# A change to a kernel

A Trainium2 kernel in raw Bass. Each change is traced through the code before it is run; then its result is given, and at the end why.

## The inputs

From the reference program:

~~~python
D_MODEL = 1024
BATCH = 1
SEQ = 1024
DEPTH = 2
BLOCK = 128
ROPE_THETA = 500000.0
ROPE_FRACTION = 4
EPS = 1e-6
CONV_CH = 512
CONV_K = 3
DIFF_HEADS = 4
DIFF_DK = 64
DIFF_DV = 128
SWA_Q_HEADS = 16
SWA_KV_HEADS = 4
SWA_HEAD_DIM = 64
SWA_WINDOW = 128
MEM_LEN = 256
XATTN_HEADS = 4
XATTN_HEAD_DIM = 128
N_GROUPS = 4
EXPERTS_PER_GROUP = 8
N_EXPERTS = N_GROUPS * EXPERTS_PER_GROUP
TOP_K = 2
EXPERT_HIDDEN = 512
A_IN = 3 * CONV_CH
DIFF_QK = DIFF_HEADS * 2 * DIFF_DK
B_IN = 2 * DIFF_QK + DIFF_HEADS * DIFF_DV
HYB_IN = A_IN + B_IN
HYB_OUT = CONV_CH + DIFF_HEADS * DIFF_DV
SWA_QW = SWA_Q_HEADS * SWA_HEAD_DIM
SWA_KVW = SWA_KV_HEADS * SWA_HEAD_DIM
SWA_IN = SWA_QW + 2 * SWA_KVW
XATTN_W = XATTN_HEADS * XATTN_HEAD_DIM
kernel_name = "hybrid_conv_diffattn_swa_sink_xmem_hmoe"
_drawn_inputs = setup_inputs
def setup_inputs(seed: int = 0) -> dict:
    key = jax.random.key(seed)
    ks = iter(jax.random.split(key, 32))
    n_even = (DEPTH + 1) // 2
    n_odd = DEPTH // 2
    f32 = jnp.float32
    def nrm(shape, scale):
        return jax.random.normal(next(ks), shape, f32) * scale
    def gain(shape):
        return 1.0 + 0.05 * jax.random.normal(next(ks), shape, f32)
    D = D_MODEL
    return {
        "x": nrm((BATCH, SEQ, D), 1.0),
        "mem": nrm((BATCH, MEM_LEN, D), 1.0),
        "mem_norm": gain((D,)),
        "mem_w_kv": nrm((D, 2 * XATTN_W), D ** -0.5),
        "norm_mix": gain((DEPTH, D)),
        "norm_xattn": gain((DEPTH, D)),
        "norm_ffn": gain((DEPTH, D)),
        "hyb_w_in": nrm((n_even, D, HYB_IN), D ** -0.5),
        "hyb_conv_w": nrm((n_even, CONV_K, CONV_CH), CONV_K ** -0.5),
        "diff_lambda": nrm((n_even, 4, DIFF_DK), 0.1),
        "diff_subln": gain((n_even, DIFF_DV)),
        "hyb_w_out": nrm((n_even, HYB_OUT, D), HYB_OUT ** -0.5),
        "swa_w_qkv": nrm((n_odd, D, SWA_IN), D ** -0.5),
        "swa_b_qkv": nrm((n_odd, SWA_IN), 0.02),
        "swa_sinks": nrm((n_odd, SWA_Q_HEADS), 0.5),
        "swa_w_out": nrm((n_odd, SWA_QW, D), SWA_QW ** -0.5),
        "swa_b_out": nrm((n_odd, D), 0.02),
        "xattn_w_q": nrm((DEPTH, D, XATTN_W), D ** -0.5),
        "xattn_w_o": nrm((DEPTH, XATTN_W, D), XATTN_W ** -0.5),
        "moe_w_group": nrm((DEPTH, D, N_GROUPS), D ** -0.5),
        "moe_b_group": nrm((DEPTH, N_GROUPS), 0.01),
        "moe_w_router": nrm((DEPTH, D, N_EXPERTS), D ** -0.5),
        "moe_b_router": nrm((DEPTH, N_EXPERTS), 0.01),
        "moe_w_gate_up": nrm((DEPTH, N_EXPERTS, D, 2 * EXPERT_HIDDEN), D ** -0.5),
        "moe_w_down": nrm((DEPTH, N_EXPERTS, EXPERT_HIDDEN, D), EXPERT_HIDDEN ** -0.5),
        "final_norm": gain((D,)),
    }
def setup_inputs(seed=0):
    import zlib
    import numpy as np
    out = dict(_drawn_inputs(seed))
    spreads = {}
    factors = {'norm_xattn': 3.13, 'swa_sinks': 5.827, 'moe_b_group': 3.819, 'moe_b_router': 3.401}
    for name, (base, spread) in spreads.items():
        noise = np.random.default_rng([zlib.crc32(name.encode()), seed]).standard_normal(out[name].shape)
        drawn = base * np.exp(spread * noise) if base else spread * noise
        out[name] = __import__('jax').numpy.asarray(drawn.astype(out[name].dtype))
    for name, factor in factors.items():
        out[name] = (out[name] * factor).astype(out[name].dtype)
    return out
~~~

## The kernel

This version passes the check below. Parts that the changes do not touch are left out, as marked.

~~~python
import math
from collections import namedtuple
from contextlib import ExitStack
import concourse.bass as bass
from concourse import mybir
P = 128
ALU = mybir.AluOpType
ACT = mybir.ActivationFunctionType
# ... lines 9 to 14 stand in the diff
S = 1024
KD = D // P
NB = S // P
# ... lines 18 to 49 left out
def build(nc, x, mem, mem_norm, mem_w_kv, norm_mix, norm_xattn, norm_ffn, hyb_w_in, hyb_conv_w,
# ... lines 51 to 54 left out
    with ctx:
# ... lines 56 to 64 left out
        def loop_sem(name, credit):
            s = sem(name)
            credits.append((s, credit))
            return s
        def give_credits(sp):
            for s, credit in credits:
                sp.sem_inc(s, credit)
# ... lines 72 to 80 left out
        prob = sb("prob", [P, 2048])
        probT = sb("probT", [P, 1024])
        qk = sb("qk", [P, 3, S])
        raw = sb("raw", [P, S])
        tmp = sb("tmp", [P, S])
# ... lines 86 to 89 left out
        ident = sb("ident", [P, P])
# ... lines 91 to 93 left out
        ident_b = sb("ident_b", [P, P], BF16)
        tri_b = sb("tri_b", [P, P], BF16)
        ones_b = sb("ones_b", [P, P], BF16)
        mask_b = sb("mask_b", [P, 2, P], BF16)
# ... lines 98 to 110 left out
        nmax = sb("nmax", [P, 2, 4])
        psum_ = sb("psum_", [P, 2, 4])
        rsum = sb("rsum", [P, 2, 4])
        ratio = sb("ratio", [P, 2])
        rows_l = raw[:, 512:640].bitcast(U32)
        rows_s = raw[:, 640:704].bitcast(U32)
        home_l = raw[:, 704:736].bitcast(U32)
        home_s = raw[:, 736:768].bitcast(U32)
        wgt = sb("wgt", [P, 2, NB])
        tile_e = raw[:, 128:128 + NTT].bitcast(I32)
# ... lines 121 to 125 left out
        pairs = [ctx.enter_context(nc.psum_tensor(f"pair{i}", [P, 1024], F32)) for i in range(3)]
        A, B, C = (t[:, :] for t in pairs)
# ... lines 128 to 143 left out
        def setup():
            cast_done = sem("constants_cast")
            lam1, lam2, lam3, lam4 = (sem(f"lambda_step{i}") for i in range(4))
            lraw = raw[:, 0:512].rearrange("p (a b) -> p a b", a=4)
            with nc.Block(no_gpsimd_drain=True) as block:
                @block.sync
                def _(sp):
                    small = [
                        (ident[:], constants[:, C_ID:C_ID + P]), (rot[:], constants[:, C_R:C_R + P]),
                        (iota[:], constants[:, C_IOTA:C_IOTA + P]),
                        (tok_id[:], constants[:, C_TOK:C_TOK + NB]),
                        (prob[:, 0:384], constants[:, C_TRI:C_TRI + 384]),
                        (vecs[:, :], vectors[:, 0:V_KEEP]),
                        (raw[:, 0:272], vectors[:, V_LAM:V_VB]),
# ... lines 158 to 165 left out
                @block.vector
                def _(dve):
                    dve.wait_ge(s_const, 112)
# ... lines 169 to 175 stand in the diff
                    nc.vector.tensor_tensor(tmp[:, 64:128], raw[:, 128:192], raw[:, 192:256],
                                            ALU.mult).then_inc(lam1, 1)
                    dve.wait_ge(lam1, 1)
                    nc.vector.tensor_reduce(lamv[:, 0:2], tmp[:, 0:128].rearrange("p (a b) -> p a b", a=2),
                                            AX, ALU.add).then_inc(lam2, 1)
                    dve.wait_ge(lam3, 1)
                    nc.vector.tensor_tensor(lamv[:, 0:1], lamv[:, 3:4], lamv[:, 2:3],
                                            ALU.subtract).then_inc(lam4, 1)
# ... lines 184 to 192 left out
                    for row, sign in ((0, 1.0), (1, -1.0)):
                        nc.vector.tensor_scalar(
                            sinks[:, row, :], raw[:, 256:272], sign, None, ALU.mult)
# ... lines 196 to 209 left out
                def _(act):
                    act.wait_ge(lam2, 1)
                    nc.scalar.activation(lamv[:, 2:4], lamv[:, 0:2], ACT.Exp).then_inc(lam3, 1)
# ... lines 213 to 222 left out
        def stream(name, nblk, src, gain, feed, kin=0, w_ready=None, bias=None, dst=hT, rows=False,
# ... lines 224 to 236 left out
            xn = [prob[:, 0:1024], prob[:, 1024:2048]]
# ... lines 238 to 247 left out
            with nc.Block(no_gpsimd_drain=True) as block:
                @block.sync
                def _(sp):
                    if window or rest:
                        give_credits(sp)
                    if bias is not None:
# ... lines 254 to 309 left out
                def _(act):
                    for c in range(nblk):
                        if feed == "load":
                            act.wait_ge((s_x if src is xs else s_mem)[c], 16)
# ... lines 314 to 319 left out
                        if rows:
# ... lines 321 to 323 left out
                            nc.scalar.activation(xq[c % 2].rearrange("p (q c f) -> p c q f", q=4, c=KD),
                                                 src[:, c, :].rearrange("p (c q f) -> p c q f", c=KD, q=4),
                                                 ACT.Copy, scale=rstd[:, c:c + 1]).then_inc(xq_done, 1)
                    if rest:
                        act.wait_ge(tr_done, 2)
                        nc.scalar.activation(dst[:, 4:8, last * P:(last + 1) * P],
                                             C[:, 512:1024].rearrange("p (k n) -> p k n", k=4), ACT.Copy).then_inc(ev_done, 1)
# ... lines 331 to 338 left out
                def _(dve):
# ... lines 340 to 394 left out
                    if feed == "project":
# ... lines 396 to 406 left out
                        nc.vector.tensor_copy(dst[:, 0:4, last * P:(last + 1) * P],
                                              C[:, 0:512].rearrange("p (k n) -> p k n", k=4)).then_inc(ev_done, 1)
# ... lines 409 to 466 left out
        def strassen_stream(name, gain, w_ready, rest, query_weights, bias=None, preload=None, x_ready=None):
# ... lines 468 to 534 left out
            with nc.Block(no_gpsimd_drain=True) as block:
# ... lines 536 to 555 left out
                def _(pool):
                    def token_sums(t):
# ... lines 558 to 566 left out
                        nc.gpsimd.tensor_tensor(a(t, 0, 1), a(t, 0, 1), a(t, 1, 1), ALU.subtract).then_inc(token_sum, 1)
                        nc.gpsimd.tensor_tensor(a(t, 1, 0), a(t, 1, 0), a(t, 0, 0), ALU.subtract).then_inc(token_sum, 1)
# ... lines 569 to 581 left out
                def _(act):
                    act.wait_ge(query_weights, 64)
                    for k in range(KD):
                        nc.scalar.activation(w_q[:, k], w_q[:, k], ACT.Copy, scale=gains[:, gain, k:k + 1]).then_inc(folded, 1)
                    for c in range(NB):
# ... lines 587 to 591 left out
                        if c < NQ:
# ... lines 593 to 595 left out
                            for a in range(2):
                                nc.scalar.activation(
                                    xq[c % 2].rearrange("p (q a) (c f) -> p a c q f", a=2, c=4)[:, a],
                                    xs[:, c, :].rearrange("p (a c q f) -> p a c q f", a=2, c=4, q=4)[:, a],
                                    ACT.Copy, scale=rstd[:, c:c + 1]).then_inc(xq_done, 1)
                    rest_scalar(act)
                @block.vector
                def _(dve):
                    last_add = {}
                    count = [0]
                    def evacuate(c):
                        for h in range(2):
                            dve.wait_ge(tr_done, 2 * (c - NQ) + h + 1)
                            nc.vector.tensor_copy(
                                hT[:, 4 * h:4 * h + 4, c * P:(c + 1) * P],
                                C[:, 512 * h:512 * h + 512].rearrange("p (k n) -> p k n", k=4)).then_inc(ev_done, 1)
# ... lines 612 to 753 left out
        def hybrid():
# ... lines 755 to 760 left out
            rope_step = loop_sem("hyb_rope_step", 8)
# ... lines 762 to 777 left out
            weighed = loop_sem("hyb_pv", 8)
# ... lines 779 to 790 left out
            vv = val[:, :].rearrange("p (n e) -> p n e", n=NB)
# ... lines 792 to 809 left out
            with nc.Block(no_gpsimd_drain=True) as block:
                @block.sync
                def _(sp):
                    give_credits(sp)
                    with sp.Fori(1, 4) as j:
                        for b in range(6):
# ... lines 816 to 823 left out
                            sp.sem_inc(passed, 1)
# ... lines 825 to 834 left out
                def _(pe):
# ... lines 836 to 895 left out
                    def scores(j, n):
                        w = (n + 1) * P
                        pe.wait_ge(exped, j * 16 + 2 * n)
                        for f in range(0, w, 512):
                            f1 = min(w, f + 512)
                            for m in range(2):
                                half = slice(64 * m, 64 * m + 64)
# ... lines 903 to 918 left out
                    def weigh(j, n):
# ... lines 920 to 926 left out
                        ins.then_inc(weighed, 1)
                    def turn_out(j):
# ... lines 929 to 931 left out
                        pe.sem_inc(passed, 1)
# ... lines 933 to 936 left out
                    with pe.Fori(1, 5) as j:
# ... lines 938 to 950 left out
                        pe.wait_ge(rope_step, j * 8 + 8)
# ... lines 952 to 964 left out
                def _(act):
                    def c_chunk(j, i):
                        if i in (0, 3):
                            c0 = CH * (i // 3)
                            act.wait_ge(chunk, j * 11 + i + 1)
                            act.wait_ge(rope_step, j * 8 + 6)
                            nc.scalar.activation(conv[:, c0:c0 + CH], pU[:, 0:CH], ACT.Copy).then_inc(c_copied, 1)
# ... lines 972 to 983 left out
                    with act.Fori(1, 5) as j:
                        act.wait_ge(qk_product, j * 7 + 1)
                        act.wait_ge(gated, j * 4)
                        nc.scalar.activation(raw[:, 0:512], A[:, 0:512], ACT.Copy).then_inc(q_kept, 1)
                        for h in range(2):
                            act.wait_ge(o_turned, j * 2 + h + 1)
                            nc.scalar.activation(
                                yT[:, bass.ds(j + 2, 1), 512 * h:512 * h + 512].rearrange("p a n -> p (a n)"),
                                C[:, 512 * h:512 * h + 512], ACT.Copy, scale=subln[:, 0:1]).then_inc(o_stored, 1)
                        act.wait_ge(v_product, j + 1)
                        nc.scalar.activation(val[:, :], A, ACT.Copy).then_inc(v_copied, 1)
# ... lines 995 to 1000 left out
                        for n in range(NB):
                            act.wait_ge(turned0, j * 8 + n + 1)
                            act.wait_ge(weighed, j * 8 + n)
                            w0 = min((n + 1) * P, 512)
                            nc.scalar.activation(probT[:, 0:w0], C[:, 0:w0], ACT.Copy).then_inc(copied0, 1)
# ... lines 1006 to 1009 left out
                    for h in range(2):
                        act.wait_ge(o_turned, 5 * 2 + h + 1)
                        nc.scalar.activation(yT[:, 7, 512 * h:512 * h + 512], C[:, 512 * h:512 * h + 512],
                                             ACT.Copy, scale=subln[:, 0:1]).then_inc(o_stored, 1)
                @block.gpsimd
                def _(pool):
                    def weight_sums(j):
# ... lines 1017 to 1019 left out
                        nc.gpsimd.tensor_tensor(S3, w11, w21, ALU.subtract).then_inc(weight_sum, 1)
# ... lines 1021 to 1023 left out
                        nc.gpsimd.tensor_tensor(S2, S1, w11, ALU.subtract).then_inc(weight_sum, 1)
                        pool.wait_ge(weight_sum, j * 4 + 3)
                        nc.gpsimd.tensor_tensor(S4, w12, S2, ALU.subtract).then_inc(weight_sum, 1)
# ... lines 1027 to 1029 left out
                    def gate_sums(j):
# ... lines 1031 to 1033 left out
                        nc.gpsimd.tensor_tensor(G3, c11, c21, ALU.subtract).then_inc(gate_sum, 1)
                        pool.wait_ge(gate_sum, j * 4 + 1)
                        nc.gpsimd.tensor_tensor(G1, c21, c22, ALU.add).then_inc(gate_sum, 1)
                        pool.wait_ge(rope_step, j * 8 + 4)
                        pool.wait_ge(gate_sum, j * 4 + 2)
                        nc.gpsimd.tensor_tensor(G2, G1, c11, ALU.subtract).then_inc(gate_sum, 1)
                        pool.wait_ge(gate_sum, j * 4 + 3)
                        nc.gpsimd.tensor_tensor(G4, c12, G2, ALU.subtract).then_inc(gate_sum, 1)
# ... lines 1042 to 1049 left out
                def _(dve):
                    def ub_chunk(j, i, first=True, last=True):
# ... lines 1052 to 1054 left out
                        if i < 6:
# ... lines 1056 to 1069 left out
                            else:
                                dve.wait_ge(chunk_sum, n + 4)
                                nc.vector.tensor_tensor(conv[:, a0], conv[:, a0], low, ALU.add).then_inc(chunk_sum, 1)
                                nc.vector.tensor_tensor(gu[:, a0], gu[:, a0], high, ALU.subtract).then_inc(chunk_sum, 1)
# ... lines 1074 to 1108 left out
                    def combine(j, n):
# ... lines 1110 to 1112 left out
                        nc.vector.reciprocal(rsum[:, 0, 0:2], psum_[:, 0, 0:2]).then_inc(ratio_step, 1)
# ... lines 1114 to 1117 left out
                        nc.vector.scalar_tensor_tensor(prob[:, 0:w], prob[:, 1024:1024 + w], ratio[:, 0:1],
                                                       prob[:, 0:w], ALU.mult, ALU.add).then_inc(combined, 1)
                    nc.vector.tensor_tensor(T3, h22, h12, ALU.subtract).then_inc(row_sum, 1)
                    dve.wait_ge(row_sum, 1)
                    nc.vector.tensor_tensor(T2, T3, h11, ALU.add).then_inc(row_sum, 1)
                    nc.vector.tensor_tensor(T1, h12, h11, ALU.subtract).then_inc(row_sum, 1)
                    dve.wait_ge(row_sum, 3)
                    nc.vector.tensor_tensor(T4, T2, h21, ALU.subtract).then_inc(row_sum, 1)
                    def sum_products(j):
# ... lines 1127 to 1131 left out
                        dve.wait_ge(weighed, j * 8)
# ... lines 1133 to 1141 left out
                        nc.vector.tensor_tensor(raw[:, 0:512], raw[:, 0:512], pU[:, :], ALU.add).then_inc(qk_sum, 1)
                        dve.wait_ge(qk_sum, j * 7 + 3)
                        dve.wait_ge(qk_product, j * 7 + 6)
                        nc.vector.tensor_tensor(raw_k[:, 0:512], raw_k[:, 0:512], pO[:, :],
                                                ALU.subtract).then_inc(qk_sum, 1)
                    def turn_pairs(j, t, src, dst, turned, scale):
                        at = j * 8 + 4 * t
                        dve.sem_inc(passed, 1)
                        nc.vector.stream_shuffle(turned, src, partner).then_inc(rope_step, 1)
                        dve.wait_ge(scored, j * 16)
                        nc.vector.scalar_tensor_tensor(dst, src, scale, rope[:, 0, :], ALU.mult,
                                                       ALU.mult).then_inc(rope_step, 1)
                        dve.wait_ge(rope_step, at + 1)
                        nc.vector.scalar_tensor_tensor(turned, turned, scale, rope[:, 1, :], ALU.mult,
                                                       ALU.mult).then_inc(rope_step, 1)
                        dve.wait_ge(rope_step, at + 3)
                        nc.vector.tensor_tensor(dst, dst, turned, ALU.add).then_inc(rope_step, 1)
                    dve.wait_ge(s_rope, 16)
                    with dve.Fori(1, 5) as j:
# ... lines 1161 to 1165 left out
                        nc.vector.tensor_tensor(raw[:, 512:1024], raw[:, 512:1024], B[:, 0:512],
# ... lines 1167 to 1169 left out
                        turn_pairs(j, 1, raw[:, :], qk[:, 0, :], tmp[:, :], 0.125)
                        for i in range(FIRST):
                            ub_chunk(j, i)
                        dve.wait_ge(rope_step, j * 8 + 8)
# ... lines 1174 to 1176 left out
                        for n in range(NB):
                            w = (n + 1) * P
                            if n > 3:
                                dve.wait_ge(turned1, j * 4 + n - 3)
                                dve.wait_ge(weighed, j * 8 + n)
                                nc.vector.tensor_copy(probT[:, 512:w], C[:, 512:w]).then_inc(copied1, 1)
                            if n + 1 < NB:
                                maxima(j, n + 1)
                            dve.wait_ge(weighed, j * 8 + n + 1)
                            nc.vector.tensor_scalar(ofull[:, n, :], pO[:, 0:P], rsum[:, 0, 0:1], None,
# ... lines 1187 to 1197 left out
                        nc.vector.tensor_reduce(ssum[:, :], osq, AX, ALU.add).then_inc(sub_step, 1)
# ... lines 1199 to 1203 left out
                        nc.vector.tensor_tensor(ofull, ofull, rstd[:, :].unsqueeze(2).broadcast_to([P, NB, P]),
# ... lines 1205 to 1224 left out
        def window_attention():
# ... lines 1226 to 1228 left out
            vb_loaded = sem("win_v_bias_loaded")
            k_doubled = sem("win_k_in_both_halves")
            raw_done = loop_sem("win_raw", 5)
# ... lines 1232 to 1237 stand in the diff
            exped = loop_sem("win_exp", NS)
            sunk_e = loop_sem("win_sink_exp", NS)
            summed = loop_sem("win_sum", NS)
            inverted = loop_sem("win_reciprocal", NS)
# ... lines 1242 to 1247 stand in the diff
            pair_product, pair_sum = sem("win_pair_product"), sem("win_pair_sum")
            pair_kept = sem("win_pair_first_kept")
            row_sum, weight_sum = sem("win_row_sum"), sem("win_weight_sum")
# ... lines 1251 to 1260 left out
            PAIR_BANKS = ((A[:, 0:512], A[:, 512:1024], B[:, 0:512], B[:, 512:1024], C[:, 0:512], C[:, 512:1024], pO[:, :]),
                          (pU[:, :], A[:, 0:512], A[:, 512:1024], B[:, 0:512], B[:, 512:1024], C[:, 0:512], C[:, 512:1024]))
            PAIR_RAW = ((raw[:, :], prob[:, 0:1024]), (probT[:, :], val[:, :]))
            flat = [W[:, 1024 * b:1024 * (b + 1)] for b in range(6)]
# ... lines 1265 to 1276 stand in the diff
                return P if s < 2 else 256
            def at(j, s):
                return j * NS + s + 1
# ... lines 1280 to 1290 left out
            def on_sync(sp):
                def double_keys(j):
                    sp.wait_ge(rope_step, j * 20 + 20)
                    sp.dma_start(Kd[0][64:128, :], Kd[0][0:64, :]).then_inc(k_doubled, 16)
                    sp.dma_start(Kd[1][0:64, :], Kd[1][64:128, :]).then_inc(k_doubled, 16)
                for j, b in [(j, b) for j in (1, 2) for b in range(NBLK)][3:]:
# ... lines 1297 to 1301 left out
                    if b == V_:
                        sp.wait_ge(turned, j * NS)
                        sp.dma_start(vbias, vectors[:, (j - 1) * P + V_VB:j * P + V_VB]
# ... lines 1305 to 1307 left out
            def on_tensor(pe):
# ... lines 1309 to 1316 left out
                            ins = nc.tensor.matmul(place[b][n], slot[b % 3][:, k, :], hT[:, k, 512 * n:512 * n + 512],
                                                   start=(k == 0), stop=(k == KD - 1))
                    ins.then_inc(product[b], 1)
# ... lines 1320 to 1355 stand in the diff
                    s1, s2, s3, s4 = weight_sums_of(u)
                    for i, (w, h) in enumerate(((a11, h11), (s3, T3), (s2, T2), (s1, T1), (a12, h21), (a22, T4), (s4, h22))):
                        if i == 0:
# ... lines 1359 to 1373 left out
                        if i == 6:
                            pe.wait_ge(pair_product, 7 * u + 7)
                            for b in (2 * u, 2 * u + 1):
                                pe.sem_inc(product[b], 1)
# ... lines 1378 to 1384 left out
                            ins = nc.tensor.matmul(A[:, 512 * n:512 * n + 512], win_slot(2, K_)[:, k, :],
                                                   hT[:, k, 512 * n:512 * n + 512], start=(k == 0), stop=(k == KD - 1))
                    ins.then_inc(product[K_], 1)
# ... lines 1388 to 1393 stand in the diff
                        pe.wait_ge(raw_done, j * 5 + 3)
                    else:
                        project_second_half()
# ... lines 1397 to 1403 left out
                                                   slot[V_ % 3][:, k, :], start=(k == 0), stop=(k == KD - 1))
                    ins.then_inc(product[V_], 1)
                    pe.wait_ge(rope_step, j * 20 + 20)
# ... lines 1407 to 1413 stand in the diff
                        if s:
                            weigh(j, s - 1)
                        turn(j, s)
# ... lines 1417 to 1432 stand in the diff
                    nc.scalar.activation(yT[:, bass.ds(4 * (j - 1) + 2 * g, 2), n * P:(n + 1) * P],
                                         oT[s % 2][:, 0:256].rearrange("p (b n) -> p b n", b=2),
                                         ACT.Copy).then_inc(o_stored, 1)
                for j in (1, 2):
                    act.wait_ge(turned, j * NS)
                    if j == 2:
                        for u in range(2):
                            act.wait_ge(pair_product, 7 * u + 1)
                            act.wait_ge(weighed, j * NS)
                            nc.scalar.activation(PAIR_RAW[u][0][:, 0:512], PAIR_BANKS[u][0], ACT.Copy).then_inc(pair_kept, 1)
                    for t in range(5) if j == 1 else (K_,):
                        act.wait_ge(product[t], j + 1)
                        act.wait_ge(rope_step, j * 20 + 4 * t - 2)
                        bias = k_bias[:, bass.ds(j - 1, 1)] if t == K_ else win_bias[:, bass.ds(4 * (j - 1) + t, 1)]
                        for n in range(2):
                            ins = nc.scalar.activation(raw[:, 512 * n:512 * n + 512],
# ... lines 1449 to 1451 left out
                    act.wait_ge(v_added, j + 1)
                    act.wait_ge(rope_step, j * 20 + 20)
                    exps(j, 0)
                    exps(j, 1)
# ... lines 1456 to 1461 stand in the diff
            def on_gpsimd(pool):
                def weight_sums(u):
                    a11, a12, a21, a22 = quarters(u)
# ... lines 1465 to 1467 left out
                    nc.gpsimd.tensor_tensor(s3, a11, a21, ALU.subtract).then_inc(weight_sum, 1)
# ... lines 1469 to 1471 left out
                    nc.gpsimd.tensor_tensor(s2, s1, a11, ALU.subtract).then_inc(weight_sum, 1)
                    pool.wait_ge(weight_sum, 4 * u + 3)
                    nc.gpsimd.tensor_tensor(s4, a12, s2, ALU.subtract).then_inc(weight_sum, 1)
                for j in (1, 2):
                    if j == 2:
# ... lines 1477 to 1493 stand in the diff
                                            sinks[:, 1, bass.ds(8 * (j - 1) + 4 * g, 4)],
                                            ALU.min).then_inc(maxed, 1)
                    dve.wait_ge(maxed, at(j, s))
                    dve.wait_ge(sunk_e, at(j, s - 2))
                    nc.vector.tensor_tensor(sinkx[:, i, :], nmax[:, i, :],
                                            sinks[:, 0, bass.ds(8 * (j - 1) + 4 * g, 4)],
                                            ALU.add).then_inc(sunk, 1)
                def reciprocals(j, s):
# ... lines 1502 to 1508 left out
                    nc.vector.reciprocal(rsum[:, i, :], psum_[:, i, :]).then_inc(inverted, 1)
                def rotate(j, n, t, src):
                    first = j * 20 + 4 * n
                    scale = 1.0 if t == K_ else 0.125
                    parts = [(Kd[0], 0, 64), (Kd[1], 64, 128)] if t == K_ else [(Q[t], 0, P)]
                    dve.wait_ge(rope_step, first)
                    dve.sem_inc(passed, 1)
                    nc.vector.stream_shuffle(tmp[:, :], src, partner).then_inc(rope_step, 1)
# ... lines 1517 to 1520 left out
                    ins.then_inc(rope_step, 1)
                    dve.wait_ge(rope_step, first + 1)
                    nc.vector.scalar_tensor_tensor(tmp[:, :], tmp[:, :], scale, rope[:, 1, :], ALU.mult,
                                                   ALU.mult).then_inc(rope_step, 1)
                    dve.wait_ge(rope_step, first + 3)
                    for dst, lo, hi in parts:
                        ins = nc.vector.tensor_tensor(dst[lo:hi, :], dst[lo:hi, :], tmp[lo:hi, :], ALU.add)
                    ins.then_inc(rope_step, 1)
                def sum_pair(u, last):
# ... lines 1530 to 1541 left out
                    dve.wait_ge(turned, 2 * NS)
                    dve.wait_ge(weighed, 2 * NS)
# ... lines 1544 to 1556 left out
                    nc.vector.scalar_tensor_tensor(qb[:, 0:512], qb[:, 0:512], bb, p4, ALU.add,
                                                   ALU.subtract).then_inc(pair_sum, 1)
                    dve.wait_ge(pair_sum, 7 * u + 6)
                for j in (1, 2):
                    if j == 1:
                        for t in range(5):
                            if t == K_:
                                nc.vector.tensor_tensor(T3, h22, h12, ALU.subtract).then_inc(row_sum, 1)
                                dve.wait_ge(row_sum, 1)
                                nc.vector.tensor_tensor(T2, T3, h11, ALU.add).then_inc(row_sum, 1)
                                nc.vector.tensor_tensor(T1, h12, h11, ALU.subtract).then_inc(row_sum, 1)
                                dve.wait_ge(row_sum, 3)
                                nc.vector.tensor_tensor(T4, T2, h21, ALU.subtract).then_inc(row_sum, 1)
                            dve.wait_ge(raw_done, j * 5 + t + 1)
                            rotate(j, t, t, raw[:, :])
                    else:
# ... lines 1573 to 1578 left out
                        rotate(j, 4, K_, raw[:, :])
                        dve.wait_ge(rope_step, j * 20 + 20)
                    dve.wait_ge(product[V_], j + 1)
                    dve.wait_ge(vb_loaded, j * 16)
                    dve.wait_ge(weighed, j * NS)
                    for n in range(2):
                        ins = nc.vector.tensor_tensor(vv[:, 4 * n:4 * n + 4, :],
                                                      place[2][n].rearrange("p (n e) -> p n e", n=4),
                                                      vbias.unsqueeze(1).broadcast_to([P, 4, P]), ALU.add)
                    ins.then_inc(v_added, 1)
# ... lines 1589 to 1603 stand in the diff
            w_q = xattn_w_q[l].rearrange("(k p) n -> p k n", p=P)
            for h in range(XH):
                sp.dma_start(slot[h], w_q[:, :, h * P:(h + 1) * P]).then_inc(cross_w_loaded[l], 16)
        def cross_attention(l):
# ... lines 1608 to 1618 left out
            weighed = sem(name + "_pv")
# ... lines 1620 to 1624 left out
            osb = [tmp[:, 0:512], tmp[:, 512:1024]]
            PR = [prob[:, 1024 * i:1024 * (i + 1)].rearrange("p (r w) -> p r w", r=4) for i in range(2)]
            SC = [t.rearrange("p (r w) -> p r w", r=4) for t in (A, B)]
# ... lines 1628 to 1635 left out
            def on_tensor(pe, last_transposes, all_added, all_evacuated):
# ... lines 1637 to 1644 left out
                def scores(s):
                    pe.wait_ge(q_ready, s + 1)
                    wait(pe, exped, s - 1)
                    for r in range(4):
                        ins = nc.tensor.matmul(SC[s % 2][:, r, :], Q[s % 4][:, r * P:(r + 1) * P],
                                               memK[:, s // 2, :], start=True, stop=True)
                    ins.then_inc(scored, 1)
                def turn(s):
                    pe.wait_ge(exped, s + 1)
                    for r in range(4):
                        if r % 2 == 0:
                            wait(pe, (copied0, copied1)[r // 2], s)
                        for b in range(MB):
                            ins = nc.tensor.transpose(C[:, (2 * r + b) * P:(2 * r + b + 1) * P],
                                                      PR[s % 2][:, r, b * P:(b + 1) * P], ident[:])
                        if r % 2:
                            ins.then_inc((turned0, turned1)[r // 2], 1)
                def weigh(s):
                    wait(pe, scaled, s)
                    for r in range(4):
                        if r % 2 == 0:
                            pe.wait_ge((copied0, copied1)[r // 2], s + 1)
                        for b in range(MB):
                            ins = nc.tensor.matmul(pO[:, r * P:(r + 1) * P],
                                                   probT[:, (2 * r + b) * P:(2 * r + b + 1) * P],
                                                   memV[:, b, P * (s // 2):P * (s // 2) + P],
                                                   start=(b == 0), stop=(b == MB - 1))
                    ins.then_inc(weighed, 1)
                def turn_out(s):
# ... lines 1674 to 1676 left out
                    for b in range(4):
                        ins = nc.tensor.transpose(pU[:, b * P:(b + 1) * P], osb[s % 2][:, b * P:(b + 1) * P],
                                                  ident[:])
# ... lines 1680 to 1705 left out
            def on_scalar(act):
                def keep_queries(s):
                    act.wait_ge(chunk, s + 1)
                    wait(act, scored, s - 3)
                    nc.scalar.activation(Q[s % 4], pU[:, :], ACT.Copy, scale=float(P) ** -0.5).then_inc(q_ready, 1)
# ... lines 1711 to 1719 left out
                def store(s):
                    act.wait_ge(o_turned, s + 1)
                    nc.scalar.activation(yT[:, s // 2, 512 * (s % 2):512 * (s % 2) + 512], pU[:, :],
                                         ACT.Copy).then_inc(o_stored, 1)
# ... lines 1724 to 1728 left out
                for s in range(NS):
                    act.wait_ge(turned0, s + 1)
                    wait(act, weighed, s)
                    nc.scalar.activation(probT[:, 0:512], C[:, 0:512], ACT.Copy).then_inc(copied0, 1)
# ... lines 1733 to 1739 left out
            def on_vector(dve):
# ... lines 1741 to 1747 left out
                for s in range(NS):
                    dve.wait_ge(exped, s + 1)
                    nc.vector.reciprocal(rsum[:, s % 2, :], psum_[:, s % 2, :]).then_inc(inverted, 1)
                    dve.wait_ge(turned1, s + 1)
                    wait(dve, weighed, s)
                    nc.vector.tensor_copy(probT[:, 512:1024], C[:, 512:1024]).then_inc(copied1, 1)
                    if s + 2 < NS:
                        maxima(s + 2)
                    dve.wait_ge(weighed, s + 1)
# ... lines 1757 to 1776 left out
        class Routing:
            def __init__(self, l, experts):
# ... lines 1779 to 1781 left out
                self.turned = sem(n_ + "_logits")
# ... lines 1783 to 1816 left out
                half = qk[:, :, :].rearrange("p a n -> p (a n)")
# ... lines 1818 to 1860 left out
            def turn_logits(self, pe, h):
# ... lines 1862 to 1865 left out
                ins.then_inc(self.turned, 1)
# ... lines 1867 to 1921 left out
            def prepare(self, dve):
# ... lines 1923 to 1944 left out
                nc.vector.tensor_tensor(self.halves, ident[:, 0:64], ident[:, 64:128], ALU.add).then_inc(self.prepared, 1)
            def scalar(self, act):
                for h in range(2):
                    act.wait_ge(self.logits_done, h + 1)
                    nc.scalar.activation(self.logT[:, 512 * h:512 * h + 512], pU[:, :],
                                         ACT.Copy).then_inc(self.logits_kept, 1)
                act.wait_ge(self.group_exp, 2)
                nc.scalar.activation(self.gexp, self.gexp, ACT.Exp).then_inc(self.group_exp, 1)
                act.wait_ge(self.pair_exp, 1)
                nc.scalar.activation(self.pe2, self.pe2, ACT.Exp).then_inc(self.pair_exp, 1)
# ... lines 1955 to 1971 left out
            def vector(self, dve, rows_stored, all_rows):
# ... lines 1973 to 2011 left out
                def choose(h):
                    b = slice(H * h, H * h + H)
                    dve.wait_ge(self.turned, h + 1)
# ... lines 2015 to 2019 left out
                    nc.vector.tensor_tensor(gexp[:, b, :], glog, bc(gmax[:, b], NG), ALU.subtract).then_inc(self.group_exp, 1)
# ... lines 2021 to 2569 left out
~~~

## The check

Each version is built for the chip and then run in the instruction-level simulator with its race detector on. The run must end, and the outputs must be finite and agree with the reference within bounds. A version can fail by a data race, a semaphore race, a deadlock, NaN or inf, wrong values, a read of memory that it has not written, or a refusal by the build. The simulator fills memory that was never written with NaN and refuses most reads of bytes that still belong to an earlier tile.

## Change 1, to the kernel above

~~~diff
--- before.py
+++ after.py
@@ -9,6 +9,7 @@
 F32 = mybir.dt.float32
 BF16 = mybir.dt.bfloat16
 U32 = mybir.dt.uint32
+U16 = mybir.dt.uint16
 I32 = mybir.dt.int32
 AX = mybir.AxisListType.X
 D = 1024
@@ -169,7 +170,7 @@
                     nc.vector.tensor_copy(ident_b[:], ident[:])
                     nc.vector.tensor_copy(tri_b[:], prob[:, 0:128])
                     nc.vector.tensor_copy(mask_b[:, 1, :], prob[:, 128:256])
-                    nc.vector.tensor_copy(mask_b[:, 0, :], prob[:, 256:384])
+                    nc.vector.tensor_tensor(mask_b[:, 0, :], prob[:, 0:128], ident[:], ALU.add)
                     nc.vector.memset(ones_b[:], 1.0)
                     nc.vector.memset(mhalf[:], -0.5)
                     nc.vector.tensor_tensor(tmp[:, 0:64], raw[:, 0:64], raw[:, 64:128], ALU.mult)
@@ -1232,6 +1233,7 @@
             rope_step = loop_sem("win_rope_step", 20)
             v_added = loop_sem("win_v_added", 1)
             scored = loop_sem("win_scores", NS)
+            picked = loop_sem("win_scores_picked", NS)
             max_step = loop_sem("win_max_step", NS)
             maxed = loop_sem("win_max", NS)
             sunk = loop_sem("win_sink_difference", NS)
@@ -1242,6 +1244,8 @@
             normed = loop_sem("win_normed", NS)
             turned = loop_sem("win_probT_psum", NS)
             copied = loop_sem("win_probT_copied", NS)
+            kept = loop_sem("win_probT_own_half", NS)
+            v_differed = loop_sem("win_v_difference", 1)
             weighed = loop_sem("win_pv", NS)
             o_stored = loop_sem("win_oT_stored", NS)
             passed = sem("win_passed")
@@ -1265,12 +1269,16 @@
             Q = [qk[:, 0, :], qk[:, 1, :], qk[:, 2, :], flat[3]]
             Kd = [flat[4], flat[5]]
             vv = val[:, :].rearrange("p (n e) -> p n e", n=NB)
-            vbias = prob[:, 1024:1152]
-            PR = [t.rearrange("p (r w) -> p r w", r=4) for t in (prob[:, 0:1024], prob[:, 1024:2048], raw[:, :])]
+            vdiff = tmp[:, :].rearrange("p (n e) -> p n e", n=NB)
+            vbias = prob[:, 1536:1664]
+            PR = [prob[:, 512 * i:512 * i + 512].rearrange("p (r w) -> p r w", r=4) for i in range(3)]
             SC = [t.rearrange("p (r w) -> p r w", r=4) for t in (A, B)]
-            cT = C.rearrange("p (r w) -> p r w", r=4)
-            pT = probT[:, :].rearrange("p (r w) -> p r w", r=4)
-            pT_by_half = probT[:, :].rearrange("p (u v w) -> p v u w", u=2, v=2)
+            cT = [C[:, 512 * i:512 * i + 512].rearrange("p (r w) -> p r w", r=4) for i in range(2)]
+            pT = [t.rearrange("p (r w) -> p r w", r=4) for t in (probT[:, :], raw[:, :])]
+            pT_by_half = [t.rearrange("p (u v w) -> p v u w", u=2, v=2) for t in (probT[:, :], raw[:, :])]
+            OWN = slice(P, 2 * P)
+            later = mask_b[:, 1, :].bitcast(U16).unsqueeze(1).broadcast_to([P, 4, P])
+            own_keys = mask_b[:, 0, :].unsqueeze(1).broadcast_to([P, 4, P])
             oT = [pO, pU]
             partner = [i + 8 if i < 8 else i - 8 if i < 16 else i for i in range(32)]
             def width(s):
@@ -1320,36 +1328,36 @@
                 def scores(j, s):
                     n, g, w = s // 2, s % 2, width(s)
                     k0 = (n - 1) * P if n else 0
-                    mask = mask_b[:, :, :].rearrange("p a b -> p (a b)")[:, 256 - w:256]
                     pe.wait_ge(exped, at(j, s - 2))
-                    for u in range(2):
-                        nc.tensor.matmul(SC[s % 2][:, 2 * u:2 * u + 2, 0:w], ident_b[:],
-                                         mask.unsqueeze(1).broadcast_to([P, 2, w]), start=True, stop=False)
+                    if n == 0:
+                        for u in range(2):
+                            nc.tensor.matmul(SC[s % 2][:, 2 * u:2 * u + 2, OWN], ident_b[:],
+                                             mask_b[:, 1, :].unsqueeze(1).broadcast_to([P, 2, P]), start=True, stop=False)
                     for t in range(2):
                         for u in range(2):
                             half = slice(64 * u, 64 * u + 64)
-                            ins = nc.tensor.matmul(SC[s % 2][:, 2 * u + t, 0:w],
+                            ins = nc.tensor.matmul(SC[s % 2][:, 2 * u + t, 2 * P - w:2 * P],
                                                    Q[2 * g + t][half, n * P:(n + 1) * P],
-                                                   Kd[g][half, k0:k0 + w], start=False, stop=(t == 1))
+                                                   Kd[g][half, k0:k0 + w], start=(n > 0), stop=(n > 0 or t == 1))
                     ins.then_inc(scored, 1)
                 def turn(j, s):
                     pe.wait_ge(normed, at(j, s))
-                    pe.wait_ge(copied, at(j, s - 1))
+                    pe.wait_ge(copied, at(j, s - 2))
                     for r in range(4):
-                        for b in range(width(s) // P):
-                            ins = nc.tensor.transpose(cT[:, r, b * P:(b + 1) * P],
-                                                      PR[s % 3][:, r, b * P:(b + 1) * P], ident[:])
+                        ins = nc.tensor.transpose(cT[s % 2][:, r, :], PR[s % 3][:, r, :], ident[:])
                     ins.then_inc(turned, 1)
                 def weigh(j, s):
-                    n, g, nb = s // 2, s % 2, width(s) // P
-                    pe.wait_ge(copied, at(j, s))
+                    n, g = s // 2, s % 2
+                    sides = [(vdiff[:, n, 64 * g:64 * g + 64], OWN, kept)]
+                    if n:
+                        sides.insert(0, (vv[:, n - 1, 64 * g:64 * g + 64], slice(0, P), copied))
                     pe.wait_ge(o_stored, at(j, s - 2))
-                    for b in range(nb):
+                    for values, keys, ready in sides:
+                        pe.wait_ge(ready, at(j, s))
                         for v in range(2):
-                            ins = nc.tensor.matmul(oT[s % 2][64 * v:64 * v + 64, 0:256],
-                                                   vv[:, n - nb + 1 + b, 64 * g:64 * g + 64],
-                                                   pT_by_half[:, v, :, b * P:(b + 1) * P],
-                                                   start=(b == 0), stop=(b == nb - 1))
+                            ins = nc.tensor.matmul(oT[s % 2][64 * v:64 * v + 64, 0:256], values,
+                                                   pT_by_half[s % 2][:, v, :, keys],
+                                                   start=(ready is copied or n == 0), stop=(ready is kept))
                     ins.then_inc(weighed, 1)
                 def project_pair(u):
                     a11, a12, a21, a22 = quarters(u)
@@ -1388,6 +1396,7 @@
                 for j in (1, 2):
                     pe.wait_ge(exped, j * NS)
                     pe.wait_ge(copied, j * NS)
+                    pe.wait_ge(kept, j * NS)
                     if j == 1:
                         for b in range(3, V_):
                             project(j, b)
@@ -1407,7 +1416,7 @@
                     pe.wait_ge(k_doubled, j * 32)
                     scores(j, 0)
                     scores(j, 1)
-                    pe.wait_ge(v_added, j + 1)
+                    pe.wait_ge(v_differed, j + 1)
                     for s in range(NS):
                         if s + 2 < NS:
                             scores(j, s + 2)
@@ -1417,16 +1426,21 @@
                     weigh(j, NS - 1)
             def on_scalar(act):
                 def exps(j, s):
-                    w, i = width(s), s % 2
+                    i = s % 2
                     act.wait_ge(maxed, at(j, s))
                     act.wait_ge(turned, at(j, s - 3))
                     act.wait_ge(inverted, at(j, s - 2))
                     for r in range(4):
-                        ins = nc.scalar.activation(PR[s % 3][:, r, 0:w], SC[i][:, r, 0:w], ACT.Exp,
+                        ins = nc.scalar.activation(PR[s % 3][:, r, :], SC[i][:, r, OWN], ACT.Exp,
                                                    bias=nmax[:, i, r:r + 1], accum_out=psum_[:, i, r:r + 1])
                     ins.then_inc(exped, 1)
                     act.wait_ge(sunk, at(j, s))
                     nc.scalar.activation(sinkx[:, 2 + i, :], sinkx[:, i, :], ACT.Exp).then_inc(sunk_e, 1)
+                def copy_turned(j, s):
+                    act.wait_ge(turned, at(j, s))
+                    act.wait_ge(weighed, at(j, s - 2))
+                    act.wait_ge(kept, at(j, s - 2))
+                    nc.scalar.activation(pT[s % 2][:, :, 0:P], cT[s % 2], ACT.Copy).then_inc(copied, 1)
                 def store(j, s):
                     act.wait_ge(weighed, at(j, s))
                     g, n = s % 2, s // 2
@@ -1456,6 +1470,7 @@
                     for s in range(NS):
                         if s:
                             store(j, s - 1)
+                        copy_turned(j, s)
                         if s + 2 < NS:
                             exps(j, s + 2)
                     store(j, NS - 1)
@@ -1477,17 +1492,22 @@
                         weight_sums(0)
                         weight_sums(1)
                     for s in range(NS):
-                        w, i = width(s), s % 2
+                        i = s % 2
                         pool.wait_ge(inverted, at(j, s))
-                        nc.gpsimd.tensor_tensor(PR[s % 3][:, :, 0:w], PR[s % 3][:, :, 0:w],
-                                                rsum[:, i, :].unsqueeze(2).broadcast_to([P, 4, w]),
+                        nc.gpsimd.tensor_tensor(PR[s % 3], PR[s % 3],
+                                                rsum[:, i, :].unsqueeze(2).broadcast_to([P, 4, P]),
                                                 ALU.mult).then_inc(normed, 1)
             def on_vector(dve):
                 def maxima(j, s):
-                    w, i, g = width(s), s % 2, s % 2
+                    i, g = s % 2, s % 2
                     dve.wait_ge(scored, at(j, s))
+                    if s < 2:
+                        dve.sem_inc(picked, 1)
+                    else:
+                        nc.vector.copy_predicated(SC[i][:, :, OWN], later, SC[i][:, :, 0:P]).then_inc(picked, 1)
+                    dve.wait_ge(picked, at(j, s))
                     dve.wait_ge(exped, at(j, s - 2))
-                    nc.vector.tensor_reduce(nmax[:, i, :], SC[i][:, :, 0:w], AX, ALU.max,
+                    nc.vector.tensor_reduce(nmax[:, i, :], SC[i][:, :, OWN], AX, ALU.max,
                                             negate=True).then_inc(max_step, 1)
                     dve.wait_ge(max_step, at(j, s))
                     nc.vector.tensor_tensor(nmax[:, i, :], nmax[:, i, :],
@@ -1589,15 +1609,20 @@
                     maxima(j, 0)
                     maxima(j, 1)
                     reciprocals(j, 0)
+                    dve.wait_ge(v_added, j + 1)
+                    dve.wait_ge(rope_step, j * 20 + 20)
+                    nc.vector.tensor_copy(vdiff[:, 0, :], vv[:, 0, :])
+                    nc.vector.tensor_tensor(vdiff[:, 1:NB, :], vv[:, 1:NB, :], vv[:, 0:NB - 1, :],
+                                            ALU.subtract).then_inc(v_differed, 1)
                     for s in range(NS):
                         if s + 2 < NS:
                             maxima(j, s + 2)
                         if s + 1 < NS:
                             reciprocals(j, s + 1)
-                        w = width(s)
-                        dve.wait_ge(turned, at(j, s))
-                        dve.wait_ge(weighed, at(j, s - 1))
-                        nc.vector.tensor_copy(pT[:, :, 0:w], cT[:, :, 0:w]).then_inc(copied, 1)
+                        dve.wait_ge(copied, at(j, s))
+                        dve.wait_ge(weighed, at(j, s - 2))
+                        nc.vector.tensor_tensor(pT[s % 2][:, :, OWN], pT[s % 2][:, :, 0:P], own_keys,
+                                                ALU.mult).then_inc(kept, 1)
             return project_block, on_sync, on_gpsimd, on_tensor, on_scalar, on_vector
         cross_w_loaded = [sem(f"cross{l}_w_loaded", keep=True) for l in range(2)]
         def load_cross(sp, l):
~~~

### Trace

**Step 1. The hunks in order.**
- `U16` is added.
- `mask_b[:, 0, :]` becomes the triangle in `prob[:, 0:128]` plus `ident`.
- Three semaphores are added: `picked` and `kept` (credit NS), and `v_differed` (credit 1).
- `PR` becomes three 512-column pieces of `prob`, and `vbias` moves to `prob[:, 1536:1664]`. `vdiff` takes `tmp`. `cT` becomes the two banks of C. `pT` becomes `probT` and `raw`.
- `scores` drops the mask matmul for n > 0. `turn` does four transposes. `weigh` uses two sides.
- PE gains waits on `kept` and `v_differed`.
- ACT gains `copy_turned`, and its `exps` read only OWN. Pool works on 128 columns.
- DVE gains `copy_predicated`, the `vdiff` build and a masked multiply.

**Step 2. Is the arithmetic still a window of 128?** Query row i of block n sees own keys c <= i and previous keys at distance 128 + i - c < 128, so c > i. Those are 128 keys, one per column c. `copy_predicated(SC[i][:, :, OWN], later, SC[i][:, :, 0:P])` puts the previous block's score where `mask_b[:, 1, :]` is nonzero, which is c > i for an additive causal mask. After the transpose the partition is c and the column is i. The output is the sum of p·V_prev over all c, plus p·(V_own - V_prev) where c <= i. `own_keys` must be 1 for partition <= column. A strict upper triangle plus the identity gives that. The constants are left out, so whether the triangle is strict and the mask zeros are +0.0 is not printed. The formula is consistent with strict. For block 0 the mask is still added, exp gives 0 for c > i, and `vdiff[:, 0]` is V itself.

**Step 3. Setup.** `prob` and `ident` are both in the seven loads that `dve.wait_ge(s_const, 112)` covers (7 × 16). The add writes bf16 to SBUF, which is legal. Another reader of the old `mask_b[:, 0]` could sit in hybrid's left-out lines 903 to 918; full causal attention needs only the diagonal mask.

**Step 4. Score matmuls and PSUM bits.** SC is 4 × 256 fp32, so rows 0 and 1 share one bank and rows 2 and 3 the next.
- For n > 0, each row is one matmul with `start=True, stop=True`. Row 1's start clears row 0's bits, but the Trainium skill's PSUM page states that only bits are cleared, not data, and nothing accumulates later.
- For n = 0, the mask matmul writes OWN of both rows with start, and the score matmuls add on `2 * P - w` = 128 to 256, the same columns.
- Row tile u goes to its own bank, so two row tiles never share one.

`SC[:, :, 0:P]` is unwritten for s < 2, and `if s < 2` skips its only read.

**Step 5. Is `copy_predicated` legal?** The PSUM page allows one PSUM tensor input on VectorE. Here the data is in PSUM and the predicate is in SBUF, a bf16 mask viewed as U16 at equal width. The output is fp32 in PSUM, a 4-byte dtype. Source columns 0:128 and destination columns 128:256 do not overlap. The destination is an output whose untouched elements stay. The Trainium skill does not say whether that destination counts as a read.

**Step 6. `picked`.** The credit is 16 and at(1, 0) = 17. `dve.sem_inc(picked, 1)` brings 17, then 18, and the copy at s = 2 brings 19 = at(1, 2). At s = 15 it is 32, and j = 2 starts at 33. DVE waits after each increment, so no wait can be met by another step's count. The sequencer increment may fire early, but it guards no data at s < 2. The reduce reads OWN after the wait on the copy's own completion.

**Step 7. `prob` and `vbias`.** PR covers 0 to 1536 and vbias 1536 to 1664, so they are disjoint. `PR[s % 3]` is rewritten by `exps` after `turned, at(j, s - 3)`. For j = 2, `PAIR_RAW[0][1]` is `prob[:, 0:1024]`. Its rotation ends before `act.wait_ge(rope_step, j * 20 + 20)`, which precedes `exps(j, 0)`. The reload of vbias waits `turned, j * NS`; that needs the turns of j = 1, which follow `v_differed` and so `v_added`, the last reader. For j = 1 the old place lay in the same `prob` upper half; the waits at 1297 to 1301 are left out.

**Step 8. `tmp` as `vdiff`.** DVE waits `v_added, j + 1` for `vv` and `rope_step, j * 20 + 20` for the last read of `tmp`. The copy of block 0 carries no increment, but the queue is FIFO and the following subtract on the same engine carries it. PE waits `v_differed`: the credit is 1, so 2 for j = 1 and 3 for j = 2. Does rotation at j = 2 overwrite `vdiff` under the last weigh? `sum_pair` prints `dve.wait_ge(weighed, 2 * NS)`, and 32 = at(1, 15). The order of calls in 1573 to 1578 is left out, but a pair's rotation needs its sum.

**Step 9. `raw` and `probT` as pT.** `copy_turned` at s = 1 first writes `raw`. ACT has by then passed `rope_step` 40, so all rotations from `raw` are done. At j = 2, ACT writes `raw` and `probT` for the pair products only after `weighed, j * NS`, and every weigh has waited `kept`. Within the loop, the copy for s = 2 waits `weighed` 17 and `kept` 17, so both readers of `pT[0]` from s = 0 have ended. The multiply waits `copied` and `weighed` for s - 2.

**Step 10. Banks of C.** `turn(s)` writes bank s % 2 after `copied, at(j, s - 2)`, while ACT may read the other bank. Before the projections of the next j, PE waits `copied` and `kept` at j·16, so C is drained.

**Step 11. `weigh`.** At s = 2: n = 1, `copied` 19, then two matmuls with start on partitions 0 to 63 and 64 to 127, which are separate quadrants. Next come `kept` 19 and two that accumulate on the same 256 columns. At s = 0 there is one side with start and stop both true. `pT_by_half[...][:, v, :, keys]` is [128, 2, 128], matching 256 outputs. `o_stored, at(j, s - 2)` guards oT.

**Step 12. Can it stall?**
- Before the loop: `maxima` 0 and 1 follow scores 0 and 1. `exps` 0 and 1 follow those, then `reciprocals` 0 and `v_differed`, which needs nothing from PE's loop.
- s = 0: PE runs scores(2) on exped(0) and turn(0) on normed(0). ACT runs copy_turned(0), then exps(2), needing maxed(2). DVE runs maxima(2) and reciprocals(1) on exped(1), then waits copied(0), which ACT issues before exps(2).
- s = 1: weigh(0) needs kept(0), already reached. ACT's store(0) follows, then copy_turned(1) and exps(3) on maxed(3), which DVE gives after scores(3).
- s = 7: DVE's reciprocals(8) needs exped(8), issued at ACT's s = 6. Then copied(7) comes from ACT after store(6), whose weigh(6) needs kept(6) from DVE's previous trip.
- s = 15: neither `maxima` nor `exps` remains, and weigh(15) closes after kept(15).

No trip waits on a later one.

**Step 13. Remaining names.** `width` remains only in `scores`, and the removed `w` has no reader left. Three more semaphores fall under the limit; the count in use is not printed.

**Step 14. Weighing.** No fault was followed to a failure. The riskiest new access is `vdiff` in `tmp`, read by PE across the whole loop. It is closed by `rope_step, j * 20 + 20` before its write and by `weighed, 2 * NS` before reuse. What remains open is the strictness of the constant triangle, the predicate's zero pattern and the predicated copy inside PSUM. The forecast is a pass; wrong values would be the next likeliest result.

Verdict before the run: it passes the check (chance of passing: 82 in 100).

### Result

The version passed the check. It also gave the right result on a Trainium2 chip.

## Why change 1 passed

A near version failed with a data race:

~~~text
PsumBankConflict: PSUM bank conflict (core 0): DVE READ(pair2) and the earlier Activation READ(pair2) both use PSUM bank 4, partitions 0-31, and nothing orders them: the earlier instruction is Activation instruction #358 and engine DVE is only synchronized with Activation instructions through #357.
Prior Instruction I-5149 : ACT Activation wait:S[win_pv]>=15 out=[dt.float32@probT_set:[[1024, 128], [256, 4], [1, 128]]] in=[dt.float32@pair2_set:[[1024, 128], [1, 512]], 0, 1, 0] func=ActivationFunctionType.Copy  update:S[win_probT_copied]++1
[cut]
~~~

From that version to this one:

~~~diff
--- before.py
+++ after.py
@@ -1344,5 +1344,4 @@
                     pe.wait_ge(normed, at(j, s))
                     pe.wait_ge(copied, at(j, s - 2))
-                    pe.wait_ge(kept, at(j, s - 2))
                     for r in range(4):
                         ins = nc.tensor.transpose(cT[s % 2][:, r, :], PR[s % 3][:, r, :], ident[:])
@@ -1441,4 +1440,5 @@
                     act.wait_ge(turned, at(j, s))
                     act.wait_ge(weighed, at(j, s - 2))
+                    act.wait_ge(kept, at(j, s - 2))
                     nc.scalar.activation(pT[s % 2][:, :, 0:P], cT[s % 2], ACT.Copy).then_inc(copied, 1)
                 def store(j, s):
@@ -1620,7 +1620,8 @@
                         if s + 1 < NS:
                             reciprocals(j, s + 1)
-                        dve.wait_ge(turned, at(j, s))
+                        dve.wait_ge(copied, at(j, s))
                         dve.wait_ge(weighed, at(j, s - 2))
-                        nc.vector.tensor_tensor(pT[s % 2][:, :, OWN], cT[s % 2], own_keys, ALU.mult).then_inc(kept, 1)
+                        nc.vector.tensor_tensor(pT[s % 2][:, :, OWN], pT[s % 2][:, :, 0:P], own_keys,
+                                                ALU.mult).then_inc(kept, 1)
             return project_block, on_sync, on_gpsimd, on_tensor, on_scalar, on_vector
         cross_w_loaded = [sem(f"cross{l}_w_loaded", keep=True) for l in range(2)]
~~~

The easiest place to break is the split of one turned tile between two engines. `copy_turned` on ACT reads `cT[s % 2]`, a bank of C, and DVE needs the same values for the masked half.

In the near version DVE also took `cT[s % 2]` as its input. Both engines waited only `turned, at(j, s)` and their other `s - 2` counts, so nothing ordered the two reads. The message names exactly this: DVE READ(pair2) against the earlier Activation READ(pair2), bank 4. I-5149 waits `win_pv` >= 15, which is at(1, -2), so it is the copy for j = 1, s = 0, writing `probT`.

The rule comes from the message and from the Trainium skill's PSUM page: two engines on one bank and quadrant collide even when both only read.

Here DVE waits `copied, at(j, s)`, 17 on that trip, and multiplies from `pT[s % 2][:, :, 0:P]`, which is SBUF. ACT is then the only reader of C in the loop, so `turn` needs only `copied, at(j, s - 2)`. The `kept` wait moved from PE to ACT, because DVE now reads the half that the next `copy_turned` to that buffer overwrites. `weighed, at(j, s - 2)` already implies it through `weigh`.

The trace in hindsight. The forecast was right. Steps 9 and 10 decided it: the multiply waits `copied` and reads `pT`, and C drains by `copied`. Neither asked whether DVE and ACT could read one bank of C together, which is the near version's fault, and step 14 ranked `vdiff` in `tmp` as the riskiest access instead. So the deciding line was quoted for another reason.

Steps 2, 3, 7 and 8 rested on left-out lines: the constants, other readers of `mask_b[:, 0]`, the waits before the `vbias` load and the order around `sum_pair`. The pass settles the triangle and the predicate's pattern as far as values go, and step 5's doubt whether the build accepts the predicated copy inside PSUM; the right result on the chip supports both there.

To carry over. When a change splits the evacuation of one PSUM bank and quadrant between ScalarE and VectorE, check that a semaphore orders their accesses, reads against reads included, or that the second engine reads the SBUF copy after the first one's count.
